# A change to a kernel

A Trainium2 kernel in Tile. Each change is traced through the code before it is run; then its result is given, and at the end why.

## The inputs

From the reference program:

~~~python
D_MODEL = 1024
BATCH = 1
SEQ = 256
DEPTH = 1
CHUNK = 64
D_MIX = 2 * D_MODEL
SSD_WIDTH = D_MIX // 2
SSD_HEAD_DIM = 64
SSD_HEADS = SSD_WIDTH // SSD_HEAD_DIM
SSD_GROUPS = 2
SSD_HPG = SSD_HEADS // SSD_GROUPS
SSD_STATE = 128
SSD_CONV = 4
SSD_CONV_CH = SSD_WIDTH + 2 * SSD_GROUPS * SSD_STATE
SC_WIDTH = D_MIX - SSD_WIDTH
SC_GROUP_DIM = 64
SC_GROUPS = SC_WIDTH // SC_GROUP_DIM
SC_CONV = 3
IN_COLS = SSD_WIDTH + SSD_CONV_CH + SSD_HEADS + 3 * SC_WIDTH
N_EXPERT_GROUPS = 4
EXPERTS_PER_GROUP = 8
N_EXPERTS = N_EXPERT_GROUPS * EXPERTS_PER_GROUP
TOP_K_IN_GROUP = 2
D_FF_EXPERT = D_MODEL // 2
EXPERT_BLOCK = 128
EPS = 1e-6
DEPTH_2 = 4
N_MIXERS = 3
N_FOX_LAYERS = (DEPTH_2 + 2) // 3
N_GLA_LAYERS = (DEPTH_2 + 1) // 3
N_GDN_LAYERS = DEPTH_2 // 3
RMS_EPS = 1e-6
FOX_HEADS = 8
FOX_HEAD_DIM = D_MODEL // FOX_HEADS
FOX_WIDTH = FOX_HEADS * FOX_HEAD_DIM
FOX_BLOCK = 128
FOX_FGATE_BIAS = 3.0
FOX_IN_DIM = 4 * FOX_WIDTH + FOX_HEADS
GLA_HEADS = 4
GLA_RANK = 16
def setup_inputs(seed=0):
    out = dict(first_inputs(seed))
    for name, value in second_inputs(seed + 1).items():
        if name != "x":
            out[name + "_2"] = value
    return out
def setup_inputs(seed=0):
    import zlib
    import numpy as np
    out = dict(_drawn_inputs(seed))
    spreads = {}
    factors = {'fox_q_gain_2': 8.0, 'fox_k_gain_2': 8.0, 'gla_o_gain_2': 4.555, 'gdn_o_gain_2': 5.685}
    for name, (base, spread) in spreads.items():
        noise = np.random.default_rng([zlib.crc32(name.encode()), seed]).standard_normal(out[name].shape)
        drawn = base * np.exp(spread * noise) if base else spread * noise
        out[name] = jnp.asarray(drawn.astype(out[name].dtype))
    for name, factor in factors.items():
        out[name] = (out[name] * factor).astype(out[name].dtype)
    return out
~~~

## The kernel

This version passes the check below. Parts that the changes do not touch are left out, as marked.

~~~python
from contextlib import ExitStack, nullcontext
import concourse.bass as bass
import concourse.tile as tile
from concourse import mybir
from concourse.bass import ds
from concourse._compat import with_exitstack
F32 = mybir.dt.float32
F32R = mybir.dt.float32r
BF16 = mybir.dt.bfloat16
I32 = mybir.dt.int32
AF = mybir.ActivationFunctionType
OP = mybir.AluOpType
AX = mybir.AxisListType
PSUM = bass.MemoryType.PSUM
P = 128
T = 256
D = 1024
KC = D // P
WIDE = T + 16
EPS = 1e-6
NEG = -1.0e30
class Env:
    def __init__(s, ctx, tc, ring=6):
        s.tc, s.nc, s.nring = tc, tc.nc, ring
        pool = lambda name, bufs, **kw: ctx.enter_context(tc.tile_pool(name=name, bufs=bufs, **kw))
        s.const = pool("const", 1)
        s.ring = pool("ring", ring)
        s.split = pool("split", 3)
        s.xp = pool("xp", 2)
        s.act = pool("act", 1)
        s.tmp = pool("tmp", 2)
        s.pd = pool("pd", 4, space=PSUM)
        s.ps = pool("ps", 4, space=PSUM)
        s.quiet = s.nc.vector
        s.plan, s.ready, s.loaded = [], None, {}
        s.make_consts()
    def make_consts(s):
        nc = s.nc
        s.ident = s.const.tile([P, P], F32, name="ident")
        nc.gpsimd.memset(s.ident, 0.0)
        nc.gpsimd.affine_select(s.ident, s.ident, pattern=[[-1, P]], compare_op=OP.not_equal, fill=1.0,
                                base=0, channel_multiplier=1)
# ... lines 43 to 63 left out
    def load_rows(s, aps, name, **kw):
        nc = s.nc
        rows = s.tmp.tile([P, P], F32, name="rows", **(kw or dict(tag="junk", bufs=1)))
        at = 0
# ... lines 68 to 72 left out
        pt = s.ps.tile([P, 512], F32, name="ps")
# ... lines 74 to 91 left out
    def softplus(s, out, x, shape):
# ... lines 93 to 98 left out
        nc.scalar.activation(e, e, AF.Exp, scale=-1.0)
# ... lines 100 to 109 left out
    def bcast_rows(s, out, cols):
        nc = s.nc
        n = cols.shape[1]
        pt = s.ps.tile([P, 512], F32, name="ps")
        for j in range(n):
            nc.tensor.transpose(pt[:, j * P:(j + 1) * P], cols[:, j:j + 1].to_broadcast([P, P]), s.ident)
        nc.scalar.copy(out, pt[:, :n * P])
        return out
    def norm_begin(s):
        st = Env.__new__(Env)
        st.x = s.parts()
        st.acc = s.tmp.tile([P, 2, T], F32, tag="q", name="sqacc")
        return st
    def parts(s):
        return s.xp.tile([P, KC, 2, T], F32R, name="x")
    def split_act(s, out, x, g):
        nc = s.nc
        nc.scalar.activation(out[:, 0], x, AF.Copy, scale=g)
        nc.vector.scalar_tensor_tensor(out[:, 1], x, g, out[:, 0], op0=OP.mult, op1=OP.subtract)
    def square_acc(s, acc, x, first):
        nc = s.nc
        if first:
            nc.scalar.activation(acc, x, AF.Square)
# ... lines 133 to 142 left out
        pt = s.ps.tile([P, 512], F32, name="ps")
# ... lines 144 to 149 left out
    def rstd_of(s, pt, width, n, name, pool=None):
# ... lines 151 to 157 left out
        pt = s.sums_tm(st.acc)
# ... lines 159 to 169 left out
        pt = s.pd.tile([P, 512], F32, name="pd")
# ... lines 171 to 175 left out
    def load_unit(s, W, r0, c0, n):
        out = []
        rows = D if n <= WIDE else D // 2
        for r in range(r0, r0 + D, rows):
            raw = s.ring.tile([P, KC * WIDE], F32, name="w")
            v = raw[:, :rows // P * n].rearrange("p (k c) -> p k c", k=rows // P)
            s.nc.sync.dma_start(v, W[r:r + rows, c0:c0 + n].rearrange("(k p) c -> p k c", p=P))
            out.append(v)
# ... lines 184 to 186 left out
    def split_unit(s, vs):
        nc = s.nc
        wh, wl = [], []
        for v in vs:
            n = v.shape[2]
            m = 4 if n <= WIDE else 2
            for k in range(0, v.shape[1], m):
                h = s.split.tile([P, 4 * WIDE], F32R, name="wh")[:, :m * n].rearrange("p (k c) -> p k c", k=m)
                l = s.split.tile([P, 4 * WIDE], F32R, name="wl")[:, :m * n].rearrange("p (k c) -> p k c", k=m)
                nc.scalar.copy(h, v[:, k:k + m])
                nc.vector.tensor_tensor(l, v[:, k:k + m], h, OP.subtract)
                wh += [h[:, i] for i in range(m)]
                wl += [l[:, i] for i in range(m)]
        return wh, wl
# ... lines 201 to 210 left out
    def dense(s, W, r0, c0, n, x, acc=None, start=True, stop=True, order=range(KC)):
        nc = s.nc
        wh, wl = s.take(W, r0, c0, n)
        if acc is None:
            acc = s.pd.tile([P, 2, T], F32, name="pd")
        for at, k in enumerate(order):
            for c in range(n // P):
                cs = slice(c * P, (c + 1) * P)
                for i, (w, p) in enumerate(((wh, 0), (wh, 1), (wl, 0))):
                    nc.tensor.matmul(acc[:, c], w[k][:, cs], x[:, k, p], start=start and c == 0 and at == 0 and i == 0,
                                     stop=stop and at == KC - 1 and i == 2, skip_group_check=True)
        s.ahead()
        return acc
    def dense_tm(s, W, c0, x, n=2 * T, order=range(KC), apart=False):
        nc = s.nc
        wh, wl = s.take(W, 0, c0, n)
# ... lines 227 to 234 left out
        for k, j in steps:
            ts = slice(j * P, (j + 1) * P)
            for i, (w, p) in enumerate(((wh, 0), (wh, 1), (wl, 0))):
# ... lines 238 to 241 left out
    def silu2(s, out, x, shape, name="th"):
        t = s.tmp.tile(shape, F32, name=name)
        s.nc.scalar.activation(t, x, AF.Tanh, scale=0.5)
        s.nc.vector.scalar_tensor_tensor(out, t, 1.0, x, op0=OP.add, op1=OP.mult)
        return out
    def cum_rows(s, ac, n, name):
        nc = s.nc
        cc = s.tmp.tile([P, 2, 64], F32, name="cc", tag="junk", bufs=1)
# ... lines 250 to 252 left out
        pt = s.ps.tile([P, 512], F32, name="ps")
# ... lines 254 to 256 left out
        hi = s.tmp.tile([64, T], F32R, tag="E", name="cum_hi")
# ... lines 258 to 262 left out
    def decay(s, h, rows, bias, out=None):
        nc = s.nc
        pe = s.ps.tile([P, 512], F32, name="ps")
        nc.tensor.matmul(pe[:, :384], s.pickr[:, h:h + 1].to_broadcast([64, P]), rows, start=True, stop=False,
# ... lines 267 to 269 left out
        E = None if out else s.tmp.tile([P, 384], F32, name="E")
# ... lines 271 to 274 left out
    def conv_silu(s, out, pq, rb2, w, b=None, after=None):
        nc = s.nc
        xp = s.pad
        with s.tc.issue_after(after) if after else nullcontext():
            nc.vector.tensor_tensor(xp[:, :, 4:], pq, rb2, OP.mult)
        cv = s.tmp.tile([P, 2, T], F32, name="cv")
        for i in range(2):
            if b is None:
                nc.scalar.activation(cv[:, i], xp[:, i, 4:], AF.Copy, scale=w(i, 3))
            else:
                nc.scalar.activation(cv[:, i], xp[:, i, 4:], AF.Identity, scale=w(i, 3), bias=b(i))
            for j in range(3):
                nc.vector.scalar_tensor_tensor(cv[:, i], xp[:, i, 1 + j:1 + j + T], w(i, j), cv[:, i],
                                               op0=OP.mult, op1=OP.add)
        t = s.tmp.tile([P, 2, T], F32, name="th")
        nc.scalar.activation(t, cv, AF.Tanh)
        out = cv if out is None else out
        nc.vector.scalar_tensor_tensor(out, t, 1.0, cv, op0=OP.add, op1=OP.mult)
        return out
def mixer(s, I, st, hT, cols, bc, later):
    nc = s.nc
    W = I["w_in"][0]
    rb = st.rb
    rb2 = rb[:, None, :].to_broadcast([P, 2, T])
    H, CB = 16, 384
    pdt = s.dense(W, 0, 2560, P, st.x)
    dtc = s.tmp.tile([16, T], F32, tag="E", name="dtc")
    nc.vector.tensor_tensor(dtc, pdt[:16, 0], rb[:16], OP.mult)
    pt = s.ps.tile([P, 512], F32, name="ps")
# ... lines 304 to 306 left out
    nc.vector.tensor_tensor(dtx, pt[:, :32].rearrange("p (j h) -> p j h", j=2),
                            bc["dt_bias"][:, None, :].to_broadcast([P, 2, H]), OP.add)
# ... lines 309 to 313 left out
    nc.vector.scalar_tensor_tensor(adt, dt, -1.0, an[:, None, :].to_broadcast([P, 2, H]), op0=OP.mult, op1=OP.mult)
    pt = s.ps.tile([P, 512], F32, name="ps")
# ... lines 316 to 324 left out
    xbc = s.act.tile([P, 12, T], F32, name="xbc")
    def xbc_pair(u):
        pq = s.dense(W, 0, 1024 + 256 * u, T, st.x)
        s.conv_silu(xbc[:, 2 * u:2 * u + 2], pq, rb2,
# ... lines 329 to 331 left out
    cbt = s.act.tile([P, 2, CB], F32, tag="b4a", name="cbt")
    for g in range(2):
        B, C = xbc[:, 8 + g], xbc[:, 10 + g]
        pt = s.ps.tile([P, 512], F32, name="ps")
# ... lines 336 to 341 left out
    for u in range(4):
        xbc_pair(u)
        pt = s.ps.tile([P, 512], F32, name="ps")
        for j in range(2):
            for i in range(2):
                nc.tensor.transpose(pt[:, (2 * j + i) * P:(2 * j + i + 1) * P], xbc[:, 2 * u + i, j * P:(j + 1) * P], s.ident)
        nc.vector.tensor_tensor(
            xdt[:, :, u * 256:(u + 1) * 256].rearrange("p j (h e) -> p j h e", h=4),
            pt.rearrange("p (j h e) -> p j h e", j=2, h=4),
            dt[:, :, 4 * u:4 * u + 4][:, :, :, None].to_broadcast([P, 2, 4, 64]), OP.mult)
        for c in (2 * u, 2 * u + 1):
            py = s.ps.tile([P, 512], F32, name="ps")
            for o in range(2):
                h = 2 * c + o
                E = s.decay(h, rows, lambda i: eb[:, 16 * i + h:16 * i + h + 1])
                M = s.tmp.tile([P, CB], F32, name="M")
                nc.vector.tensor_tensor(M, E, cbt[:, h // 8], OP.mult)
                half = slice(64 * o, 64 * o + 64)
                hs = slice(64 * h, 64 * h + 64)
                nc.tensor.matmul(py[half, :P], xdt[:, 0, hs], M[:, :P], start=True, stop=True)
                nc.tensor.matmul(py[half, P:T], xdt[:, 1, hs], M[:, P:T], start=True, stop=False)
                nc.tensor.matmul(py[half, P:T], xdt[:, 0, hs], M[:, T:], start=False, stop=True)
            nc.vector.scalar_tensor_tensor(y[:, c], xbc[:, c], bc["d_skip"][:, c:c + 1], py[:, :T], op0=OP.mult, op1=OP.add)
# ... lines 365 to 368 left out
    for u in range(4):
        pc = s.dense(W, 0, 3600 + 256 * u, T, st.x)
        cs_ = s.tmp.tile([P, 2, T], F32, name="cv")
        nc.vector.tensor_tensor(cs_, pc, rbsq[:, None, :].to_broadcast([P, 2, T]), OP.mult)
        pv = s.dense(W, 0, 4624 + 256 * u, T, st.x)
        xp = s.pad
        nc.vector.tensor_tensor(xp[:, :, 4:], pv, cs_, OP.mult)
        cv = s.tmp.tile([P, 2, T], F32, name="cv")
        for i in range(2):
            c = 2 * u + i
            nc.scalar.activation(cv[:, i], xp[:, i, 4:], AF.Copy, scale=sw[:, 16 + c:17 + c])
            for j in range(2):
                nc.vector.scalar_tensor_tensor(cv[:, i], xp[:, i, 2 + j:2 + j + T], sw[:, 8 * j + c:8 * j + c + 1],
                                               cv[:, i], op0=OP.mult, op1=OP.add)
        nc.vector.tensor_tensor(cv, cv, rb2, OP.mult)
        pb = s.dense(W, 0, 2576 + 256 * u, T, st.x)
        sc = s.tmp.tile([P, 2, T], F32, name="th")
        nc.vector.tensor_tensor(sc, pb, cv, OP.mult)
        sq = s.tmp.tile([P, 2, T], F32, name="sq")
        nc.scalar.activation(sq, sc, AF.Square)
        pt = s.ps.tile([P, 512], F32, name="ps")
# ... lines 390 to 397 left out
        nc.vector.tensor_copy(rx, r[:, :, None].to_broadcast([P, 8, 64]))
        pt = s.ps.tile([P, 512], F32, name="ps")
# ... lines 400 to 409 left out
    for g in range(2):
        acc = s.tmp.tile([P, 2, T], F32, tag="q", name="sqacc")
        for u in (2 * g, 2 * g + 1):
            pz = s.dense(W, 0, 256 * u, T, st.x)
            z = s.tmp.tile([P, 2, T], F32, name="cv")
            nc.vector.tensor_tensor(z, pz, rb2, OP.mult)
            s.silu2(z, z, [P, 2, T])
            nc.vector.scalar_tensor_tensor(y[:, 2 * u:2 * u + 2], z, 0.5, y[:, 2 * u:2 * u + 2], op0=OP.mult, op1=OP.mult)
            s.square_acc(acc, y[:, 2 * u:2 * u + 2], u == 2 * g)
        pt = s.sums_tm(acc)
# ... lines 420 to 431 left out
def load_x(s, I):
    nc = s.nc
    xt = s.act.tile([P, 2, D], F32, name="xdt")
    src = I["x"][0].rearrange("(j p) c -> p j c", p=P)
    for c in range(2):
        cs = slice(512 * c, 512 * c + 512)
        nc.sync.dma_start(xt[:, :, cs], src[:, :, cs])
    return xt
def norm_x(s, st, xt, mix, hT):
    nc = s.nc
    pts = []
    for u in range(4):
        pt = s.ps.tile([P, 512], F32, name="ps")
        for i in range(2):
            for j in range(2):
                nc.tensor.transpose(pt[:, (2 * i + j) * P:(2 * i + j + 1) * P],
                                    xt[:, j, (2 * u + i) * P:(2 * u + i + 1) * P], s.ident)
        pts.append(pt.rearrange("p (i t) -> p i t", i=2))
    ss = s.tmp.tile([P, 4], F32, name="ss")
    junk = s.tmp.tile([P, 512], F32, name="sq")
    def squares(c):
        for j in range(2):
            nc.scalar.activation(junk, xt[:, j, 512 * c:512 * c + 512], AF.Square, accum_out=ss[:, 2 * c + j:2 * c + j + 1])
# ... lines 455 to 495 left out
NE, NG, EPG, CAP, F = 32, 4, 8, 32, 512
def moe_consts(s, I, norm):
    nc = s.nc
    s.wr = s.const.tile([P, KC, NG + NE], F32, name="wr")
    nc.gpsimd.dma_start(s.wr[:, :, :NG], I["w_router_group"][0].rearrange("(k p) g -> p k g", p=P))
    for g in range(NG):
        nc.gpsimd.dma_start(s.wr[:, :, NG + EPG * g:NG + EPG * (g + 1)],
                            I["w_router_expert"][0, g].rearrange("(k p) e -> p k e", p=P))
    nc.gpsimd.tensor_tensor(s.wr, s.wr, norm[:, :, None].to_broadcast([P, KC, NG + NE]), OP.mult)
    s.norm8 = s.const.tile([P, KC], F32, name="norm8")
    nc.gpsimd.dma_start(s.norm8, I["norm_ffn"][0].rearrange("(p k) -> p k", k=KC))
    s.earlier = {}
    for n in (NG, EPG):
# ... lines 509 to 511 left out
    s.before = s.const.tile([P, P], BF16, name="before")
    nc.gpsimd.memset(s.before, 1.0)
    nc.gpsimd.affine_select(s.before, s.before, pattern=[[1, P]], compare_op=OP.is_gt, fill=0.0,
                            base=0, channel_multiplier=-1)
    s.onesb = s.const.tile([P, P], BF16, name="onesb")
    nc.gpsimd.memset(s.onesb, 1.0)
    s.slot = s.const.tile([P, CAP], F32, name="slot")
    nc.gpsimd.iota(s.slot, pattern=[[1, CAP]], base=-1000, channel_multiplier=0, allow_small_or_imprecise_dtypes=True)
def rank_of(s, v, name):
    nc = s.nc
    _, m, n = v.shape
    gt = s.tmp.tile([P, m, n, n], BF16, name=name + "_gt", tag="kk", bufs=1)
    eq = s.tmp.tile([P, m, n, n], BF16, name=name + "_eq", tag="qkp", bufs=1)
    vi = v[:, :, :, None].to_broadcast([P, m, n, n])
    vj = v[:, :, None, :].to_broadcast([P, m, n, n])
    nc.vector.tensor_tensor(eq, vj, vi, OP.is_equal)
    nc.vector.tensor_tensor(eq, eq, s.earlier[n][:, None].to_broadcast([P, m, n, n]), OP.mult)
    nc.vector.tensor_tensor(gt, vj, vi, OP.is_gt)
    nc.vector.tensor_tensor(gt, gt, eq, OP.add)
    r = s.tmp.tile([P, m, n], F32, name=name + "_rank", bufs=1)
    nc.vector.tensor_reduce(r, gt, AX.X, OP.add)
    return r
def route_begin(s):
    st = Env.__new__(Env)
    st.acc = s.tmp.tile([P, 2, T], F32, tag="q", name="sqacc")
    st.hn = s.act.tile([P, 2, KC, P], F32, tag="xdt", name="hn")
    st.logits = s.ps.tile([P, 512], F32, name="ps")
    return st
def route_pair(s, st, u, h):
    nc = s.nc
    n = NG + NE
    pt = s.ps.tile([P, 512], F32, name="ps")
# ... lines 544 to 551 left out
    for j in range(2):
        nc.scalar.copy(st.hn[:, j, :, 32 * u:32 * u + 32], pt[:, j * T:(j + 1) * T].rearrange("p (q k) -> p k q", k=KC))
# ... lines 554 to 558 left out
        pt = s.sums_tm(st.acc, sq)
        s.keep_warm(s.sums.ins, 16)
        st.r = s.rstd_of(pt[:, :2], D, 2, "rstd_moe", s.act)
def route(s, st):
    nc = s.nc
    el = s.tmp.tile([P, 2, NG, EPG], F32, name="logits", bufs=1)
    gl = s.tmp.tile([P, 2, NG], F32, name="glogits", bufs=1)
    L = st.logits[:, :2 * (NG + NE)].rearrange("p (j n) -> p j n", j=2)
    nc.vector.tensor_copy(gl, L[:, :, :NG])
    nc.vector.tensor_copy(el.rearrange("p j g e -> p j (g e)"), L[:, :, NG:])
    small = lambda n, name: s.tmp.tile([P, 2, n], F32, name=name, bufs=1)
# ... lines 570 to 585 stand in the diff
    nc.tensor.matmul(pt[:, :NE], s.before, cb[:, 0], start=True, stop=True)
    nc.tensor.matmul(pt[:, NE:2 * NE], s.before, cb[:, 1], start=True, stop=False)
    done = nc.tensor.matmul(pt[:, NE:2 * NE], s.onesb, cb[:, 0], start=False, stop=True)
    s.keep_warm(done.ins, 12)
    chosen = first_two("chosen", F32)
    pos = s.act.tile([P, 2, NE], F32, name="pos")
    nc.vector.scalar_tensor_tensor(pos, chosen, -1000.0, pt[:, :2 * NE].rearrange("p (j e) -> p j e", j=2),
# ... lines 593 to 599 stand in the diff
    nc.vector.tensor_tensor(ge, gl, gm.to_broadcast([P, 2, NG]), OP.subtract)
    for j in range(2):
        nc.scalar.activation(ge[:, j], ge[:, j], AF.Exp, scale=r[:, j:j + 1])
    gw = small(1, "gw")
    nc.vector.tensor_reduce(gw, ge, AX.X, OP.add)
    nc.vector.reciprocal(gw, gw)
    one, val = [], []
    for i in range(2):
        o = small(EPG, f"one{i}")
        nc.vector.tensor_scalar(o, rk, float(i), None, op0=OP.is_equal)
        m = small(EPG, "esm")
        nc.vector.tensor_tensor(m, es, o, OP.mult)
        v = small(1, f"val{i}")
        nc.vector.tensor_reduce(v, m, AX.X, OP.add)
        one.append(o)
        val.append(v)
    w1 = small(1, "w1")
    nc.vector.tensor_tensor(w1, val[1], val[0], OP.subtract)
    for j in range(2):
        nc.scalar.activation(w1[:, j], w1[:, j], AF.Exp, scale=r[:, j:j + 1])
    w0 = small(1, "w0")
# ... lines 621 to 624 left out
    g2 = small(EPG, "g2")
    nc.vector.tensor_tensor(g2, one[0], w0.to_broadcast([P, 2, EPG]), OP.mult)
    g3 = small(EPG, "g3")
    nc.vector.tensor_tensor(g3, one[1], w1.to_broadcast([P, 2, EPG]), OP.mult)
    nc.vector.tensor_tensor(g2, g2, g3, OP.add)
    gates = s.act.tile([P, 2, NE], F32, name="gates")
    nc.vector.tensor_tensor(gates.rearrange("p j (g e) -> p j g e", g=NG), gb,
                            g2[:, :, None, :].to_broadcast([P, 2, NG, EPG]), OP.mult)
    yield gates
    over = s.act.tile([P, 2, NE], F32, name="over")
    nc.vector.tensor_scalar(over, pos, float(CAP - 1000), None, op0=OP.is_ge)
    nc.vector.tensor_tensor(over, over, chosen, OP.mult)
    ob = s.tmp.tile([P, 2, NE], BF16, name="over_b", bufs=1)
    nc.vector.tensor_copy(ob, over)
    pt = s.ps.tile([P, 512], F32, name="ps")
# ... lines 640 to 643 left out
    tot = s.tmp.tile([P, 1], F32, name="over_sum", bufs=1)
    nc.vector.tensor_reduce(tot, pt[:, :NE], AX.X, OP.add)
    nc.vector.tensor_copy(cnt[:, NE:], tot)
    nc.vector.tensor_tensor(over, over, gates, OP.mult)
    yield over, cnt
class Stream:
    def __init__(s, env, half, other):
        s.e, s.n = env, 0
        def slot(pool, *tags):
# ... lines 653 to 674 stand in the diff
        out = []
        for h, t in enumerate(tiles):
            t = t.rearrange("p (a b) -> p a b", a=a)
            for k in range(0, a, step):
# ... lines 679 to 681 left out
def overflow(s, I, hn, r, g, hT, over, cnt):
# ... lines 683 to 688 left out
    with s.tc.If(total > 0):
        with s.tc.For_i(0, NE, 1) as e:
            here = nc.values_load(cnt[0:1, ds(e, 1)], min_val=0, max_val=T)
            with s.tc.If(here > 0):
                pick = s.tmp.tile([P, NE], F32, name="ov_pick", bufs=1)
                nc.vector.tensor_scalar(pick, e0, now, None, op0=OP.is_equal)
                gate = s.tmp.tile([P, 2], F32, name="ov_gate", bufs=1)
                for j in range(2):
                    m = s.tmp.tile([P, NE], F32, name="ov_m", bufs=1)
                    nc.vector.tensor_tensor(m, pick, over[:, j], OP.mult)
                    nc.vector.tensor_reduce(gate[:, j:j + 1], m, AX.X, OP.add)
# ... lines 700 to 705 left out
                for c in range(KC):
                    pt = s.ps.tile([P, 512], F32, name="ps")
                    for j in range(2):
                        nc.tensor.transpose(pt[:, j * P:(j + 1) * P], hn[:, j, c], s.ident)
                    x = s.tmp.tile([P, T], F32, tag="E", name="ov_x")
                    nc.scalar.activation(x, pt[:, :T], AF.Copy, scale=g[:, c:c + 1])
                    for i, (tag, name) in enumerate((("cv", "w_gate"), ("th", "w_up"))):
                        w = load(tag, name, c, slice(0, 512))
                        for j in range(2):
                            nc.tensor.matmul(pts[2 * i + j], x[:, j * P:(j + 1) * P], w, start=c == 0, stop=c == KC - 1)
                ats = []
                for j in range(2):
                    x = s.tmp.tile([P, F], F32, tag="q", name="ov_g")
                    nc.vector.tensor_scalar(x, pts[j], r[:, j:j + 1], None, op0=OP.mult)
                    t = s.tmp.tile([P, F], F32, tag="sq", name="ov_t")
                    nc.scalar.activation(t, x, AF.Tanh, scale=0.5)
# ... lines 722 to 724 left out
                    pt = s.ps.tile([P, 512], F32, name="ps")
# ... lines 726 to 729 left out
                    ats.append(at)
                pts = [s.ps.tile([P, 512], F32, name="ps") for _ in range(4)]
                for f in range(4):
                    for h, tag in enumerate(("cv", "th")):
# ... lines 734 to 738 left out
                                                 stop=f == 3, skip_group_check=True)
                for u in range(4):
                    nc.vector.tensor_tensor(hT[:, 2 * u:2 * u + 2], hT[:, 2 * u:2 * u + 2],
                                            pts[u].rearrange("p (i t) -> p i t", i=2), OP.add)
            nc.vector.tensor_scalar(now, now, 1.0, None, op0=OP.add)
def moe(s, I, rt, g, hT):
    nc = s.nc
    xt4 = s.xp.tile([P, 4, KC, P], F32, tag="x", name="xt")
    xt2 = xt4[:, :2]
    stream = Stream(s, xt4[:, 1].rearrange("p k t -> p (k t)"), xt4[:, 2:].rearrange("p i k t -> p (i k t)"))
    def load(name, e, i):
        a = 4 if name != "w_down" else 2
        return stream.load(I[name][0, e].rearrange("(p n) c -> p n c", p=P)[:, a * i:a * (i + 1)],
                           name == "w_down" and 4 * i + e >= 4 + NE - 1)
    order = [(name, e, i) for q in range(NE // 4) for name in ("w_gate", "w_up", "w_down") for i in range(2)
             for e in range(4 * q, 4 * q + 4)]
    order.insert(len(stream.first) - 1, order.pop(7))
    w = {}
    def ahead(q):
        for key in order[len(w):24 * (q + 1) + len(stream.cycle) - 1]:
# ... lines 759 to 761 left out
    gates = None
    hn = rt.hn
    for q in range(NE // 4):
        s1 = s.tmp.tile([P, 2, 4, CAP], F32, name="E")
# ... lines 766 to 774 stand in the diff
            for c in range(4):
                for j in range(2):
                    nc.tensor.matmul(pt[:, c * P:(c + 1) * P], hn[:, j, 4 * h + c], sl[:, j], start=j == 0, stop=j == 1)
            for c in range(4):
                nc.scalar.activation(xt[:, 4 * h + c], pt[:, c * P:(c + 1) * P], AF.Copy, scale=g[:, 4 * h + c:4 * h + c + 1])
        gather(0)
        if q:
            gather(1)
        gates = next(steps) if q == 0 else gates
        gs = s.tmp.tile([P, 2, P], F32, name="rstd_b")
        nc.vector.tensor_tensor(gs.rearrange("p j (e c) -> p j e c", e=4), s1,
                                gates[:, :, 4 * q:4 * q + 4][:, :, :, None].to_broadcast([P, 2, 4, CAP]), OP.mult)
        pt = s.ps.tile([P, 512], F32, name="ps")
        for j in range(2):
            nc.tensor.transpose(pt[:, j * P:(j + 1) * P], gs[:, j], s.ident)
        gst = s.tmp.tile([P, T], F32, tag=("kk", "qkp")[q % 2], name="gst", bufs=1)
        nc.vector.tensor_copy(gst, pt[:, :T])
        ahead(q)
        if q == 2:
            overflow(s, I, hn, r, g, hT, *next(steps))
        def four(name):
            out = s.pd.tile([P, 512], F32, name="pd")
            for k in range(KC):
                for j in range(4):
                    mm = nc.tensor.matmul(out[32 * j:32 * j + 32], xt[:, k, 32 * j:32 * j + 32], w[name, 4 * q + j, k // 4][k % 4],
                                          start=k == 0, stop=k == KC - 1, tile_position=(0, 32 * j), skip_group_check=True)
                if q == 0 and k == 3 and name == "w_gate":
                    with s.tc.issue_after(mm.ins):
# ... lines 803 to 811 stand in the diff
        at = s.tmp.tile([P, 4, P], F32, name="sq")
        nc.scalar.copy(at, pt.rearrange("p (f t) -> p f t", f=4))
        ys = [s.tmp.tile([P, 512], F32, tag=tag, name="ys") for tag in "qk"]
        py = [s.pd.tile([P, 512], F32, name="pd") for _ in range(2)]
        for f in range(4):
# ... lines 817 to 826 left out
            pt = s.ps.tile([P, 512], F32, name="ps")
# ... lines 828 to 834 left out
def second_cols(s, I):
# ... lines 836 to 845 left out
    qk = s.const.tile([P, 2], F32, name="fox_qk")
    nc.vector.scalar_tensor_tensor(qk, A[:, 104:106], float(P) ** -0.5, A[:, 106:108], op0=OP.mult, op1=OP.mult)
    cols["fox_qk"] = qk
# ... lines 849 to 875 left out
    s.above = s.const.tile([P, P // 2], F32, name="above")
    nc.gpsimd.memset(s.above, 0.0)
    nc.gpsimd.affine_select(s.above, s.above, pattern=[[-2, P // 2]], compare_op=OP.not_equal, fill=1.0, base=0,
                            channel_multiplier=1)
# ... lines 880 to 883 left out
def gate_z(s, st, zs, c0, pz):
# ... lines 885 to 887 left out
    t = s.tmp.tile([P, 512], F32, name="th") if n == T else None
    for j in range(2):
        tj = t[:, j * T:(j + 1) * T] if n == T else s.tmp.tile([P, 512], F32, name="th")
        nc.scalar.activation(tj, pz[j][:, :n], AF.Tanh, scale=st.rh[:, j:j + 1])
# ... lines 892 to 894 left out
    pt = s.ps.tile([P, 512], F32, name="ps")
# ... lines 896 to 898 left out
    pt = pt.rearrange("p (i t) -> p i t", i=2)
# ... lines 900 to 906 left out
def project(s, Wo, o, hT, order=range(KC)):
# ... lines 908 to 912 left out
def fox(s, I, idx, st, hT, cols, then=None, result=None):
    nc = s.nc
    W = I["fox_w_in_2"][idx]
# ... lines 916 to 918 left out
    zs = s.ring.tile([P, 2, D], F32, tag="w", name="zs")
# ... lines 920 to 928 left out
    def forget():
        pt = s.ps.tile([P, 512], F32, name="ps")
# ... lines 931 to 933 left out
        cc = s.tmp.tile([P, 2, P], F32, name="M")
# ... lines 935 to 939 left out
        pt = s.ps.tile([P, 512], F32, name="ps")
# ... lines 941 to 943 left out
        cr = s.tmp.tile([P, T], F32R, tag="kk", name="cr", bufs=1)
        nc.scalar.copy(cr, ct)
        cl = s.tmp.tile([P, T], F32R, tag="qkp", name="cl", bufs=1)
# ... lines 947 to 953 left out
        one = lambda n: s.ones[:n, None, :].to_broadcast([n, 2, P])
        pin = s.tc.keep_in_program_order
        pin(nc.scalar.copy(keys[64:].rearrange("p (j t) -> p j t", j=2), s.ones[64:, None, :].to_broadcast([64, 2, P])))
        pin(nc.scalar.copy(base[:64].rearrange("p (j t) -> p j t", j=2), one(64)))
        return keys, base
    def values(u):
        pv = tm(2048 + 512 * u)
        for j in range(2):
            nc.scalar.activation(v[:, j, 512 * u:512 * u + 512], pv[j], AF.Copy, scale=r[:, j:j + 1])
    n4, qk, E, PT, f = {}, {}, {}, {}, {}
    def normed(u, w):
        ss = s.tmp.tile([P, 2, 4], F32, name="ss")
        junk = s.tmp.tile([P, P], F32, name="junk", bufs=1)
        pq = tm(1024 * w + 512 * u)
        for j in range(2):
            for i in range(4):
                nc.scalar.activation(junk, pq[j][:, i * P:(i + 1) * P], AF.Square, scale=r[:, j:j + 1],
                                     accum_out=ss[:, j, i:i + 1])
        g = s.rstd_of(ss.rearrange("p j i -> p (j i)"), P, 8, "fq").rearrange("p (j i) -> p j i", j=2)
        nc.vector.tensor_tensor(g, g, r[:, :, None].to_broadcast([P, 2, 4]), OP.mult)
        yield
        for j in range(2):
            n = n4[w, j] = s.tmp.tile([P, 4, P], F32, name="cv")
            nc.vector.tensor_tensor(n, pq[j].rearrange("p (i d) -> p i d", i=4), g[:, j, :, None].to_broadcast([P, 4, P]), OP.mult)
    def turn(u, w):
        for o in range(2):
            pt = s.ps.tile([P, 512], F32, name="ps")
# ... lines 981 to 983 left out
            q = qk[2 * u + o, w] = s.tmp.tile([P, 2, T], F32, name="qk"[w])
            pt = pt.rearrange("p (i t) -> p i t", i=2)
            if w == 0:
                nc.scalar.activation(q, pt, AF.Copy, scale=cols["fox_qk"][:, idx:idx + 1])
# ... lines 988 to 990 left out
    def logits(u):
        for i in range(2):
            h = 2 * u + i
            q, k = qk[u, 0][:, i], qk[u, 1][:, i]
            lc = s.tmp.tile([P, T], F32R, tag=("kk", "qkp")[i], name="lc", bufs=1)
            nc.gpsimd.tensor_scalar(lc, base, s.pick[:, h:h + 1], None, op0=OP.mult)
            pl = s.ps.tile([P, 512], F32, name="ps")
# ... lines 998 to 1004 left out
            e = E[h] = s.tmp.tile([P, 384], F32, name="E")
            sm = s.tmp.tile([P, 2], F32, name="sm")
            for j, cs in enumerate(halves):
                nc.vector.tensor_reduce(m[:, j:j + 1], pl[:, cs], AX.X, OP.max, negate=True)
# ... lines 1009 to 1012 left out
    def flip(u):
        for h in (2 * u, 2 * u + 1):
            pt = s.ps.tile([P, 512], F32, name="ps")
            for a in range(3):
                nc.tensor.transpose(pt[:, a * P:(a + 1) * P], E[h][:, a * P:(a + 1) * P], s.ident)
            PT[h] = s.tmp.tile([P, 384], F32, name="M")
            nc.scalar.copy(PT[h], pt[:, :384])
    def attend(u):
        for h in (2 * u, 2 * u + 1):
            hs = slice(h * P, (h + 1) * P)
            po = s.ps.tile([P, 512], F32, name="ps")
# ... lines 1024 to 1026 left out
            for j in range(2):
                nc.scalar.activation(og[:, j, hs], po[:, j * P:(j + 1) * P], AF.Copy, scale=f[h][:, j:j + 1])
# ... lines 1029 to 1077 left out
def gla(s, I, st, hT, cols):
    nc = s.nc
    W = I["gla_w_in_2"][0]
# ... lines 1081 to 1084 left out
    zs = s.ring.tile([P, 2, D], F32, tag="w", name="zs")
    S = s.act.tile([P, 3, 4, 256], F32, tag="xbc", name="S")
    at = s.act.tile([P, 4, 2, P], F32, tag="b4b", name="at")
    kdt = s.act.tile([P, 2, 512], F32, tag="b4a", name="kdt")
# ... lines 1089 to 1094 left out
    first = s.dense_tm(W, 1024, st.x)
    gt = s.tmp.tile([P, 2, 32], F32, name="gt", bufs=1)
# ... lines 1097 to 1100 left out
    def values(u):
        pv = s.dense_tm(W, 1024 + 512 * u, st.x) if u else first
        for j in range(2):
            nc.scalar.activation(v[:, j, 512 * u:512 * u + 512], pv[j], AF.Copy, scale=r[:, j:j + 1])
    values(0)
    pt = s.ps.tile([P, 512], F32, name="ps")
    for j in range(2):
        nc.tensor.transpose(pt[:32, j * P:(j + 1) * P], gt[:, j], s.ident)
    gl = s.tmp.tile([32, T], F32, tag="E", name="gl")
    nc.vector.tensor_copy(gl, pt[:32, :T])
    four = s.xp.tile([P, 4, 4, T], F32, tag="x", name="qk")
    la = four[:, 2].rearrange("p a b -> p (a b)").rearrange("p (j c) -> p j c", j=2)
    pts, es = [], []
    for j in range(2):
        pt = s.ps.tile([P, 512], F32, name="ps")
        nc.tensor.matmul(pt, gl[:, j * P:(j + 1) * P], wg, start=True, stop=True)
        e = s.tmp.tile([P, 512], F32, tag="cv", name="e")
        nc.scalar.activation(e, pt, AF.Abs)
        nc.scalar.activation(e, e, AF.Exp, scale=-1.0)
        pts.append(pt)
        es.append(e)
    for j in range(2):
        nc.scalar.activation(es[j], es[j], AF.Ln, bias=1.0)
        nc.vector.scalar_tensor_tensor(la[:, j], pts[j], 0.0, es[j], op0=OP.min, op1=OP.subtract)
    values(1)
    qd, ki, kd = four[:, 0], four[:, 1], four[:, 3]
# ... lines 1127 to 1129 left out
    rb2 = rb[:, None, :].to_broadcast([P, 2, T])
    for u in range(2):
        pt = s.ps.tile([P, 512], F32, name="ps")
# ... lines 1133 to 1142 left out
        d = s.tmp.tile([P, 2, T], F32, name="th")
        nc.vector.tensor_tensor(d.rearrange("p i (n l) -> p i n l", n=4), bcc[:, :, :, 63:].to_broadcast([P, 2, 4, 64]), bcc,
# ... lines 1145 to 1147 left out
        nc.scalar.activation(ki[:, us], bc, AF.Exp, scale=-1.0)
        nc.vector.tensor_copy(dec[:, us], qd[:, us].rearrange("p i (n l) -> p i n l", n=4)[:, :, :, 63])
        nc.vector.tensor_tensor(qd[:, us], qd[:, us], rbq[:, None, :].to_broadcast([P, 2, T]), OP.mult)
# ... lines 1151 to 1159 left out
    def intra(u):
        us = slice(2 * u, 2 * u + 2)
        pt = s.ps.tile([P, 512], F32, name="ps")
# ... lines 1163 to 1166 left out
        pt = s.ps.tile([P, 512], F32, name="ps")
# ... lines 1168 to 1171 left out
        nc.vector.copy_predicated(at[:, us].rearrange("p i j t -> p (i j) t"),
                                  s.btri.bitcast(I32)[:, None, :].to_broadcast([P, 4, P]),
# ... lines 1174 to 1178 left out
            pt = s.ps.tile([P, 512], F32, name="ps")
# ... lines 1180 to 1185 left out
    def result(u):
        ss = s.tmp.tile([P, 2, 2], F32, name="ss")
        junk = s.tmp.tile([P, T], F32, tag="M", name="junk")
        pos = []
        for i in range(2):
            h = 2 * u + i
            po = s.ps.tile([P, 512], F32, name="ps")
# ... lines 1193 to 1202 left out
            pos.append(po)
        f = s.rstd_of(ss.rearrange("p i j -> p (i j)"), 256, 4, "fq").rearrange("p (i j) -> p i j", i=2)
        nc.vector.tensor_tensor(f, f, st.rh[:, None, :].to_broadcast([P, 2, 2]), OP.mult)
        for i in range(2):
            hv = slice(512 * u + 256 * i, 512 * u + 256 * i + 256)
            for j in range(2):
                nc.scalar.activation(og[:, j, hv], pos[i][:, j * T:(j + 1) * T], AF.Copy, scale=f[:, i, j:j + 1])
# ... lines 1210 to 1227 left out
def gdn(s, I, st, hT, cols):
    nc = s.nc
    W = I["gdn_w_in_2"][0]
    rb2 = st.rb[:, None, :].to_broadcast([P, 2, T])
    cw = cols["gconv_w"]
    r = st.r
    zs = s.ring.tile([P, 2, D], F32, tag="w", name="zs")
    pz = s.dense_tm(W, 2816, st.x, WIDE)
    first = s.dense(W, 0, 512, T, st.x)
# ... lines 1237 to 1246 left out
    nc.vector.scalar_tensor_tensor(g, sp[:, :, :8], -1.0, an[:, None, :].to_broadcast([P, 2, 8]), op0=OP.mult, op1=OP.mult)
    pt = s.ps.tile([P, 512], F32, name="ps")
# ... lines 1249 to 1257 left out
    def unit(u):
        pq = first if u == 2 else s.dense(W, 0, 256 * u, T, st.x)
        return s.conv_silu(None, pq, rb2, lambda i, j: cw[:, 16 * j + 2 * u + i:16 * j + 2 * u + i + 1], after=made.get(2))
    def l2(k, q):
        pt = s.ps.tile([P, 512], F32, name="ps")
# ... lines 1263 to 1275 left out
        for w, x in enumerate((k, q)):
            pt = s.ps.tile([P, 512], F32, name="ps")
            for a in range(4):
                nc.tensor.transpose(pt[:, a * P:(a + 1) * P], f[:, 4 * w + a:4 * w + a + 1].to_broadcast([P, P]), s.ident)
            n = s.tmp.tile([P, 2, T], F32, name="kq"[w])
            nc.vector.tensor_tensor(n, pt.rearrange("p (i t) -> p i t", i=2), x, OP.mult)
            out.append(n)
        return out
    U = s.act.tile([P, 8, 384], F32, tag="xbc", name="U")
    Qd = s.act.tile([P, 8, T], F32, tag="y", name="Qd")
    Qx = s.act.tile([P, 8, P], F32, tag="b4b", name="Qx")
    TV = s.xp.tile([P, 2, 16, P], F32, tag="x", name="TV")
    Tm, Vm = TV[:, 0], TV[:, 1]
    two = s.act.tile([P, 2, 384], F32, tag="b4a", name="qkp")
    keep = lambda g4: (two[:, g4] if g4 < 2 else s.tmp.tile([P, 384], F32, name="qkp", bufs=1) if g4 == 2
                       else s.tmp.tile([P, 384], F32, tag="M", name="qkp"))
    qkp = {}
    def queries(g4):
        for h in (2 * g4, 2 * g4 + 1):
            nc.vector.tensor_tensor(Qd[:, h], Qd[:, h], qkp[g4][:, :T], OP.mult)
            nc.vector.tensor_tensor(Qx[:, h], Qx[:, h], qkp[g4][:, T:], OP.mult)
    def systems(u, kn, qn):
        for i in range(2):
# ... lines 1299 to 1301 left out
            for x in (k, q):
                pt = s.ps.tile([P, 512], F32, name="ps")
# ... lines 1304 to 1306 left out
                prod.append(s.tmp.tile([P, 384], F32, name="kk", bufs=1) if x is k else keep(g4))
# ... lines 1308 to 1328 left out
        pt = s.ps.tile([P, 512], F32, name="ps")
# ... lines 1330 to 1332 left out
    def first(g4):
        t, v = sys4(Tm, g4), sys4(Vm, g4)
        nc.gpsimd.tensor_copy(v, s.ident[:, None, :].to_broadcast([P, 4, P]))
        odd = lambda x: x.rearrange("p o (n c) -> p o n c", c=2)[:, :, :, 1]
        made[g4] = nc.vector.copy_predicated(odd(v.rearrange("p (o j) t -> p o (j t)", o=2)).rearrange("p o (j n) -> p o j n", j=2),
                                  s.above.bitcast(I32)[:, None, None, :].to_broadcast([P, 2, 2, P // 2]),
                                  odd(U[:, 2 * g4:2 * g4 + 2, :T]).rearrange("p o (j n) -> p o j n", j=2)).ins
        nc.scalar.copy(t, flip(v))
    for g4 in range(4):
        first(g4)
    X, last = {}, [None]
# ... lines 1344 to 1346 left out
    def lower(i):
        lev, g4 = divmod(i, 4)
        t = sys4(Tm, g4)
        pt = s.ps.tile([P, 512], F32, name="ps")
# ... lines 1351 to 1353 left out
        X[i] = s.tmp.tile([P, 4, P], F32, tag="kq"[i % 2], name="X")
        xl, xr = halves(X[i], lev)
        nc.gpsimd.memset(xr, 0.0)
        nb = P // (4 << lev)
        last[0] = nc.vector.tensor_tensor(
            xl, halves(pt.rearrange("p (a t) -> p a t", a=4), lev)[0],
                                s.below[:, lev, :nb][:, None, :, None].to_broadcast([P, 4, nb, 2 << lev]), OP.mult).ins
    def update(i):
        lev, g4 = divmod(i, 4)
        t, v, x = sys4(Tm, g4), sys4(Vm, g4), X[i]
        l, m, out, side = (v, x, t, 0) if lev < 4 else (x, v, v, 1)
        out = halves(out, lev)[side]
        pt = s.ps.tile([P, 512], F32, name="ps")
# ... lines 1367 to 1378 left out
        pt = s.ps.tile([P, 512], F32, name="ps")
# ... lines 1380 to 1401 left out
        pt = s.ps.tile([P, 512], F32, name="ps")
# ... lines 1403 to 1414 left out
    def across(g4, j):
        pb = s.ps.tile([P, 512], F32, name="ps")
# ... lines 1417 to 1420 left out
        nb = nbs[g4] = s.tmp.tile([P, T], F32, tag="E", name="nb") if g4 % 2 else s.tmp.tile([P, T], F32, tag="M", name="nb")
# ... lines 1422 to 1430 left out
    def result(u):
        ss = s.tmp.tile([P, 8], F32, name="ss")
        junk = s.tmp.tile([P, P], F32, name="junk", bufs=1)
        po, pts = [], []
        for g4 in (2 * u, 2 * u + 1):
            pt = s.ps.tile([P, 512], F32, name="ps")
            pts.append(pt)
# ... lines 1438 to 1445 left out
        for a, x in enumerate(po):
            if a < 4:
                nc.scalar.activation(junk, x, AF.Square, accum_out=ss[:, a:a + 1])
            elif a % 4 == 0:
                sq = s.tmp.tile([P, 512], F32, name="sq")
                nc.scalar.activation(sq, pts[a // 4], AF.Square)
                nc.vector.tensor_reduce(ss[:, a:a + 4], sq.rearrange("p (a d) -> p a d", a=4), AX.X, OP.add)
# ... lines 1453 to 1457 left out
        nc.vector.tensor_tensor(f2, f2, st.rh[:, None, :].to_broadcast([P, 4, 2]), OP.mult)
# ... lines 1459 to 1480 left out
def between(s, cols):
    nc = s.nc
    gg = s.const.tile([P, KC], F32, name="gg")
    nc.vector.tensor_tensor(gg, cols["final"], cols["norm"][:, :KC], OP.mult)
    st = s.norm_begin()
    st.acc2 = s.tmp.tile([P, 2, T], F32, tag="q", name="sqacc2")
    def pair(u, h):
# ... lines 1488 to 1492 left out
        for i in range(2):
            nc.scalar.activation(sq[:, i], h[:, i], AF.Square, scale=cols["final"][:, 2 * u + i:2 * u + i + 1])
        if u:
            nc.vector.tensor_tensor(st.acc2, st.acc2, sq, OP.add)
    def end(hT):
# ... lines 1498 to 1502 left out
        rr = s.tmp.tile([P, 4], F32, name="rstd1", bufs=1)
# ... lines 1504 to 1506 left out
        def finish():
            rb1 = s.tmp.tile([P, T], F32, name="rstd_b")
            s.bcast_rows(rb1, rr[:, :2])
            for c in range(KC):
# ... lines 1511 to 1525 left out
    rows = s.act.tile([P, 2, D], F32, tag="xbc", name="rows")
    for u in range(4):
        pt = s.ps.tile([P, 512], F32, name="ps")
# ... lines 1529 to 1538 left out
            o = s.tmp.tile([P, 512], F32, name="cv")
# ... lines 1540 to 1545 left out
def two_blocks(ctx: ExitStack, tc: tile.TileContext, I, out):
# ... lines 1547 to 1550 left out
    xt = load_x(s, I)
# ... lines 1552 to 1573 left out
    pair = end = None
    for u in moe(s, I, rt, s.norm8, hT):
        if u == 0:
            pair, end = between(s, cols2)
# ... lines 1578 to 1610 left out
~~~

## The check

Each version is built for the chip and then run in the instruction-level simulator with its race detector on. The run must end, and the outputs must be finite and agree with the reference within bounds. A version can fail by a data race, a semaphore race, a deadlock, NaN or inf, wrong values, a read of memory that it has not written, or a refusal by the build. The simulator fills memory that was never written with NaN and refuses most reads of bytes that still belong to an earlier tile. Tile gives a tile its slot at its first write; tiles of one tag take their slots in the order in which the code first writes them, while other ready work may be reordered; a deadlock over slots is found when the kernel is built. The race detector takes semaphore waits and drains, with what follows from them, as order. Queue order serves between TensorE's matmuls and transposes, except in the row-tile case below; on another engine it does not order a compute instruction's write after an earlier compute instruction's read, whatever the distance. It also counts as data races, when nothing orders them, two engines on one PSUM bank and 32-partition quadrant, reads included; two matmuls from different row tiles of one tiling mode into one bank and quadrant; and two Pool instructions in which different Q7 cores both read or both write the same 16 partitions, the cores being counted from each operand's start partition. A wait on an engine's compute instruction covers its earlier compute instructions. Most reads of SBUF or PSUM bytes last written under another tensor's name are refused, padding included.

## Change 1, to the kernel above

~~~diff
--- before.py
+++ after.py
@@ -570,16 +570,17 @@
     gone = small(NG, "gone")
     nc.vector.tensor_scalar(gone, rank_of(s, gl, "rg"), 0.0, None, op0=OP.is_equal)
     gb = gone[:, :, :, None].to_broadcast([P, 2, NG, EPG])
-    every = rank_of(s, el.rearrange("p j g e -> p (j g) e"), "re").rearrange("p (j g) e -> p j g e", j=2)
-    def inside(name, v):
-        em = s.tmp.tile([P, 2, NG, EPG], F32, name="em", bufs=1)
-        nc.vector.tensor_tensor(em, v, gb, OP.mult)
-        o = small(EPG, name)
-        nc.vector.tensor_reduce(o, em.rearrange("p j g e -> p j e g"), AX.X, OP.add)
-        return o
+    em = s.tmp.tile([P, 2, NG, EPG], F32, name="em", bufs=1)
+    nc.vector.tensor_tensor(em, el, gb, OP.mult)
+    es = small(EPG, "es")
+    nc.vector.tensor_reduce(es, em.rearrange("p j g e -> p j e g"), AX.X, OP.add)
+    rk = rank_of(s, es, "re")
+    two = small(EPG, "two")
+    nc.vector.tensor_scalar(two, rk, 1.5, None, op0=OP.is_lt)
     def first_two(name, dt):
         o = s.act.tile([P, 2, NE], dt, name=name)
-        nc.vector.scalar_tensor_tensor(o.rearrange("p j (g e) -> p j g e", g=NG), every, 1.5, gb, op0=OP.is_lt, op1=OP.mult)
+        nc.vector.tensor_tensor(o.rearrange("p j (g e) -> p j g e", g=NG),
+                                two[:, :, None, :].to_broadcast([P, 2, NG, EPG]), gb, OP.mult)
         return o
     cb = first_two("chosen_b", BF16)
     pt = s.ps.tile([P, 512], F32, name="ps")
@@ -593,7 +594,6 @@
                                    op0=OP.mult, op1=OP.add)
     yield pos
     r = st.r
-    es, rk = inside("es", el), inside("rk", every)
     gm = small(1, "gm")
     nc.vector.tensor_reduce(gm, gl, AX.X, OP.max)
     ge = small(NG, "ge")
@@ -653,22 +653,22 @@
             return lambda: [pool.tile([P, KC * T // len(tags)], F32, tag=tag, name="we") for tag in tags]
         def more():
             return [env.tmp.tile([P, 512], F32, tag=tag, name="we") for tag in ("k", "k", "q")] + [env.act.tile([P, 512], F32, name="we4")]
-        s.cycle = [slot(env.ring, "w")] * env.nring + [slot(env.split, "wh", "wl")] * 3
-        s.cycle += [slot(env.act, "b4a", "b4b"), slot(env.act, "xbc")]
-        s.first = [more, s.cycle[-2], s.cycle[-1], slot(env.act, "y"), slot(env.tmp, "cv", "th", "cv", "th")]
         pair = []
         def second(i):
             def tiles():
-                if i == 0:
+                if not pair:
                     pair.append(env.xp.tile([P, 2, KC * T], F32, tag="x", name="we"))
                 return [pair[0][:, i]]
             return tiles
-        s.first += [lambda: [other]] + s.cycle[:-2] + [second(0), second(1)]
+        early = [slot(env.act, "b4a", "b4b"), slot(env.act, "xbc"), slot(env.act, "y")]
+        late = [slot(env.ring, "w")] * env.nring + [slot(env.split, "wh", "wl")] * 3 + [second(0), second(1)]
+        s.cycle = early + late
+        s.first = [more] + early + [slot(env.tmp, "cv", "th", "cv", "th"), lambda: [other]] + late
         s.first.append(lambda: [env.tmp.tile([P, 512], F32, tag="sq", name="we") for _ in range(2)]
                        + [half[:, 512 * i:512 * i + 512] for i in range(2)])
     def load(s, src, fine):
         i = s.n - len(s.first)
-        tiles = s.first[s.n]() if i < 0 else s.cycle[(i - 2) % len(s.cycle)]()
+        tiles = s.first[s.n]() if i < 0 else s.cycle[i % len(s.cycle)]()
         s.n += 1
         a = src.shape[1] // len(tiles)
         step = 1 if fine else a
@@ -766,9 +766,7 @@
         for j in range(2):
             nc.vector.tensor_tensor(s1[:, j], pos[:, j, 4 * q:4 * q + 4][:, :, None].to_broadcast([P, 4, CAP]),
                                     s.slot[:, None, :].to_broadcast([P, 4, CAP]), OP.is_equal)
-        sl = s.tmp.tile([P, 2, 4 * CAP], F32, name="M")
-        for j in range(2):
-            nc.vector.tensor_scalar(sl[:, j], s1[:, j].rearrange("p e c -> p (e c)"), r[:, j:j + 1], None, op0=OP.mult)
+        sl = s1.rearrange("p j e c -> p j (e c)")
         xt = xt2[:, q % 2]
         def gather(h):
             pt = s.ps.tile([P, 512], F32, name="ps")
@@ -803,9 +801,18 @@
                         gather(1)
             return out
         pg = four("w_gate")
-        a = s.silu2(s.tmp.tile([P, F], F32, name="cv"), pg, [P, F])
+        pt = s.ps.tile([P, 512], F32, name="ps")
+        for j in range(2):
+            nc.tensor.matmul(pt[:, :1], sl[:, j], r[:, j:j + 1], start=j == 0, stop=j == 1)
+        rs = s.tmp.tile([P, 2], F32, name="rslot")
+        nc.vector.tensor_scalar(rs[:, :1], pt[:, :1], 0.5, None, op0=OP.mult)
+        nc.vector.scalar_tensor_tensor(rs[:, 1:], rs[:, :1], 2.0, rs[:, :1], op0=OP.mult, op1=OP.mult)
+        t = s.tmp.tile([P, F], F32, name="th")
+        nc.scalar.activation(t, pg, AF.Tanh, scale=rs[:, :1])
+        a = s.tmp.tile([P, F], F32, name="cv")
+        nc.vector.scalar_tensor_tensor(a, t, 1.0, pg, op0=OP.add, op1=OP.mult)
         pu = four("w_up")
-        nc.vector.scalar_tensor_tensor(a, a, 0.5, pu, op0=OP.mult, op1=OP.mult)
+        nc.vector.scalar_tensor_tensor(a, a, rs[:, 1:], pu, op0=OP.mult, op1=OP.mult)
         pt = s.ps.tile([P, 512], F32, name="ps")
         for f in range(4):
             nc.tensor.transpose(pt[:, f * P:(f + 1) * P], a[:, f::4], s.ident)
~~~

### Trace

1. The hunks in order.
   - Routing: `em`, `es`, `rk` and the new `two` are made before `first_two`. `rank_of(..., "re")` shrinks from [P,8,8] to [P,2,8]. `every` and the later `es, rk` line go.
   - Stream: `s.cycle` gains `act` tag `y` and `second(0)`, `second(1)`. `second` allocates only `if not pair`, and the index becomes `i % len(s.cycle)`.
   - Gather: the `M` tile goes. `sl` is a view of `s1` (tag `E`), no longer scaled by `r`.
   - Experts: one `ps` tile and two one-column matmuls make the slot's `r`, then `rslot` [P,2], `th` and `cv` tiles.

2. Routing values. `em = el * gb` keeps one group, and the sum over `g` gives that group's eight logits plus zeros, which is exact. `rank_of(s, es, "re")` has m=2, n=8. `s.earlier[8]` exists, because `for n in (NG, EPG)` builds it. `two` is rank < 1.5. `first_two` multiplies `two` [P,2,(4),8] by `gb` [P,2,4,(8)], the same mask as before. Does anything read `es` or `rk` before a write? `one[i]` and `m` read them after `yield pos`, and both are now written before `first_two`. Sound.

3. Slots in routing. The second `rank_of` takes tags `kk` and `qkp` (bufs=1) after the first call's tiles. The first call's last read of `gt` is its `tensor_reduce`, and of `eq` its add; both are traced earlier, so the slots free. `two` has its own tag and lives until `chosen`.

4. Slot scale algebra. With x = pg unscaled and r the slot's value, `rs0 = r/2` and `rs1 = 2·(r/2)² = r²/2`. Then a = (tanh(rx/2)+1)·x, times r²/2, times pu, which equals silu(r·pg)·(r·pu). Do the partitions agree? `pg` rows are `32*j + slot`, and the columns of `sl` run (e c) = 32e + c. They agree. An empty slot gives r = 0 and a zero row.

5. Operands of the new instructions. The matmuls take `sl[:, j]` [128,128] and `r[:, j:j+1]` [128,1] from SBUF and write `pt[:, :1]`, start at j=0 and stop at j=1. The VectorE operations have at most one PSUM tensor input each (`pt`, `pg`, `pu`), and the scalar `rs[:, 1:]` is in SBUF. The Trainium skill's PSUM page allows one such input. `rs[:, 1:]` reads `rs[:, :1]` written just before, an order that Tile supplies with a wait.

6. Tags `th` and `cv` at q=0 still hold load 4, four pieces `cv, th, cv, th`. Order index 4 is (w_gate, 0, 1), read inside `four("w_gate")`, which precedes the new `th` and `cv` writes. The slots free in time. `s1` now stays live past `overflow` at q=2, leaving `ov_x` one of the two `E` slots. Each `ov_x` is last read by that c's matmuls in the printed lines, so one slot can serve in turn. Lines 700-705 and 726-729 are left out.

7. Stream counts. `early` has 3 entries, `late` 6+3+2 = 11, so `cycle` has 14. `first` is 1+3+1+1+11+1 = 18, as before. Loads n=0..17 use `first`: more, b4, xbc, y, cv/th, other, ring at 6..11, split at 12..14, second at 15 and 16, the last at 17. From n=18, entry (n−18) % 14. `second(0)` and `second(1)` are entries 12 and 13, so they recur at n = 30, 31, then 44, 45, then 58, 59, and last at 184, 185.

8. Question: does every entry give a fresh tile on reuse? `slot(...)` calls `pool.tile` each time, so a later load under the same tag waits for the release of the earlier tile. `second` does not: after n=15 `pair` is non-empty, and `return [pair[0][:, i]]` gives the same tile and the same bytes. For that tile only access order in the code protects the old contents.

9. What n=15 and 16 hold. The order for q=0 is gate at 0..7, up at 8..15, down at 16..23. `order.insert(17, order.pop(7))` shifts indices 8..17 down by one, so n=15 is (w_down, 0, 0) and n=16 is (w_down, 1, 0). They are needed by the `py` stage of q=0.

10. When n=30 and 31 are traced. `ahead(0)` runs over `order[len(w):24 * (q + 1) + len(stream.cycle) - 1]`, up to 24+13 = 37, so n=0..36 are all traced by its end. That call stands above `def four` and above the `py` loop. Loads 30 and 31, (w_gate, 6, 1) and (w_gate, 7, 1), thus write `pair[0][:, 0]` and `pair[0][:, 1]` before any matmul that reads w_down of experts 0 and 1 has been traced. The body of `ahead` (lines 759-761) is left out, but its slice and the single printed call in the loop set the count.

11. Does a dependency save the old contents? Tile tracks RAW, WAR and WAW from the access history. When load 30 is traced, the history holds only load 15's write, so it waits for that write alone. The `py` matmuls are traced later and take a RAW on load 30. They read gate rows of experts 6 and 7, under the views kept in `w["w_down", 0, 0]` and `w["w_down", 1, 0]`.

12. Middle and last trips. `ahead(1)` covers n=37..60. Loads 44, 45 and then 58, 59 overwrite the tile before q=1 reads loads 30 and 31, so experts 6 and 7 also get foreign gate weights. At q=7, `ahead(7)` traces n=181..191, with 184 and 185 in `pair`; these are (w_down, 28, 0) and (w_down, 29, 0), and nothing overwrites them afterwards. Earlier victims are certain.

13. Other failure forms at this place. Each load fills its whole half with real weights, 2048 floats per partition, so the bytes are written, finite and under one tensor's name. Load 30 waits for load 15, and the matmuls wait for the newer load, so no race appears. Does the longer hold on an `xp` slot block `between`'s `x`? The last reads of `xt4` and `pair` are both in q=7's matmuls, traced before `st.x` in the `u` steps, so no cycle shows.

14. Ranking. The stale-buffer fault is fixed by code order and holds on every schedule: at q=0 experts 0 and 1 multiply by parts of other experts' gate weights. No build refusal, deadlock or race is met first in the printed lines. The outputs should be finite and far from the reference, unless experts 0 and 1 and the later victims had no tokens, which 256 tokens over 32 experts makes implausible. The forecast is wrong values.

Verdict before the run: it gives wrong values (chance of passing: 5 in 100).

### Result

The version deadlocked.

~~~text
DeadlockException: Deadlock detected!
Tile we_3533 (needed by I-3534, InstDMACopy from kernel.py::679) is waiting for a slot of tag 'y' of pool 'act' (bufs=1); all of that tag's slots are held by we_3325.
Tile we_3547 (needed by I-3549, InstDMACopy from kernel.py::679) is waiting for a slot of tag 'wh' of pool 'split' (bufs=3); all of that tag's slots are held by we_3339, we_3343, we_3347.
Tile we_3535 (needed by I-3536, InstDMACopy from kernel.py::679) is waiting for a slot of tag 'w' of pool 'ring' (bufs=6); all of that tag's slots are held by we_3327, we_3329, we_3331, we_3333, we_3335, we_3337.
Tile we_3548 (needed by I-3550, InstDMACopy from kernel.py::679) is waiting for a slot of tag 'wl' of pool 'split' (bufs=3); all of that tag's slots are held by we_3340, we_3344, we_3348.
Tile we_3561 (needed by I-3563, InstDMACopy from kernel.py::679) is waiting for a slot of tag 'b4a' of pool 'act' (bufs=1); all of that tag's slots are held by we_3353.
Tile we_3562 (needed by I-3564, InstDMACopy from kernel.py::679) is waiting for a slot of tag 'b4b' of pool 'act' (bufs=1); all of that tag's slots are held by we_3354.
Tile we_3565 (needed by I-3566, InstDMACopy from kernel.py::679) is waiting for a slot of tag 'xbc' of pool 'act' (bufs=1); all of that tag's slots are held by we_3531.
Tile ov_x_3665 (needed by I-3621, BassTileConditionalBlock from kernel.py::689) is waiting for a slot of tag 'E' of pool 'tmp' (bufs=2); only 1 of that tag's slots is held (by E_3495), but this control-flow block can't start until as many are free as its body uses.
If the tiles on a line above must be live at the same time, raise bufs= for their tag or give some of them another tag.
  line 1614, in kernel: with tile.TileContext(nc, schedule_with_timeline_sim=True) as tc:
~~~

## Trying a fix

The last line of the message is the root: the overflow block needs both slots of tag `E`, for `ov_x`, and `E_3495` holds one. That tile is q=2's `s1`. The change made `sl` a view of it and put the `rs` matmuls after `four("w_gate")`, which the code reaches only after `overflow`. The block waits for `s1`; `s1` waits for work behind the block. The `y`, `w`, `wh`, `wl`, `b4a`, `b4b` and `xbc` loads likely wait behind that stalled work. The last read of `s1` has to stand before the block; computing `rs` there needs no extra `E` slot. The message does not show the separate fault of steps 8 to 12: `if not pair` reuses one tile. A new tile is needed whenever `i == 0`.

~~~diff
--- before.py
+++ after.py
@@ -657,6 +657,6 @@
         def second(i):
             def tiles():
-                if not pair:
-                    pair.append(env.xp.tile([P, 2, KC * T], F32, tag="x", name="we"))
+                if i == 0:
+                    pair[:] = [env.xp.tile([P, 2, KC * T], F32, tag="x", name="we")]
                 return [pair[0][:, i]]
             return tiles
@@ -788,4 +788,10 @@
         gst = s.tmp.tile([P, T], F32, tag=("kk", "qkp")[q % 2], name="gst", bufs=1)
         nc.vector.tensor_copy(gst, pt[:, :T])
+        pt = s.ps.tile([P, 512], F32, name="ps")
+        for j in range(2):
+            nc.tensor.matmul(pt[:, :1], sl[:, j], r[:, j:j + 1], start=j == 0, stop=j == 1)
+        rs = s.tmp.tile([P, 2], F32, name="rslot")
+        nc.vector.tensor_scalar(rs[:, :1], pt[:, :1], 0.5, None, op0=OP.mult)
+        nc.vector.scalar_tensor_tensor(rs[:, 1:], rs[:, :1], 2.0, rs[:, :1], op0=OP.mult, op1=OP.mult)
         ahead(q)
         if q == 2:
@@ -802,10 +808,4 @@
             return out
         pg = four("w_gate")
-        pt = s.ps.tile([P, 512], F32, name="ps")
-        for j in range(2):
-            nc.tensor.matmul(pt[:, :1], sl[:, j], r[:, j:j + 1], start=j == 0, stop=j == 1)
-        rs = s.tmp.tile([P, 2], F32, name="rslot")
-        nc.vector.tensor_scalar(rs[:, :1], pt[:, :1], 0.5, None, op0=OP.mult)
-        nc.vector.scalar_tensor_tensor(rs[:, 1:], rs[:, :1], 2.0, rs[:, :1], op0=OP.mult, op1=OP.mult)
         t = s.tmp.tile([P, F], F32, name="th")
         nc.scalar.activation(t, pg, AF.Tanh, scale=rs[:, :1])
~~~

At q=2 the gathers, `gs` and `rs` now all read `s1` before the block, so both `E` slots and the `ps` tile come free; only `rslot` crosses it. Load 30 gets a new `x` tile once q=0's reads of loads 15 and 16 end, and load 44 once q=1's gate reads end, so the order runs forward. The risks are a left-out user of `x` or `y` late in the stream, or a total in SBUF not reached before. A pass is more likely than not. Chance of passing: 77 in 100.

The patched version passed the check.

The pass confirms that the patched lines remove the slot cycle and clear the check; it was not run on a chip. No run tested the `pair` hunk alone, so that hunk is not proven. The patch cures the fault and keeps the change; it gives up placing the `rs` work behind `four("w_gate")`. "only `rslot` crosses it" is false: `xt` and the expert weights cross the block too.

## Why change 1 failed

As the message puts it, this control-flow block can't start until as many slots of tag `E` are free as its body uses. A tile written before the block and read behind it, which the body itself does not use, therefore must not hold a slot that the body needs for its own tiles. Before the change the scaled copy under tag `M` took the gather's reads, and `gs`, the last printed reader of `s1`, stood ahead of `overflow(...)`.

On a chip. The build stops while the instructions are being ordered, so no program exists and nothing reaches a chip.

The trace in hindsight. Step 6 went wrong. It saw that `s1` "now stays live past `overflow` at q=2" and closed that with "one slot can serve in turn". It assumed that a body tile which can be reused trip after trip needs one slot, but the block reserves what its body uses before it starts. The printed code showed the clash: `ov_x` is made on every trip of `for c in range(KC)`, under a tag of a two-slot pool, and the new reader of `sl` stands after the call. Step 14's "No build refusal, deadlock or race" rests on that closure.

The aliasing fault of steps 8 to 12 recounts correctly. Its wrong values were never seen, since the build stopped first. The patched version makes a new tile at each `i == 0` and passes.

To carry over. When a tile becomes a view of another, or gains a later reader, check whether its life now spans a `tc.If` block whose body uses the same tag: by the message the block needs all the slots its body uses free before it starts, even where one slot would do in turn.
